# A change to a kernel

A Trainium2 kernel in raw Bass. Each change is traced through the code before it is run; then its result is given, and at the end why.

## The inputs

From the reference program:

~~~python
D_MODEL = 1024
BATCH = 1
SEQ = 256
DEPTH = 2
HEAD_DIM = 64
MOBA_HEADS = 8
SWA_HEADS = 8
SWA_KV_HEADS = 2
MOBA_WIDTH = MOBA_HEADS * HEAD_DIM
SWA_WIDTH = SWA_HEADS * HEAD_DIM
SWA_KV_WIDTH = SWA_KV_HEADS * HEAD_DIM
MIX_WIDTH = MOBA_WIDTH + SWA_WIDTH
IN_WIDTH = 3 * MOBA_WIDTH + SWA_WIDTH + 2 * SWA_KV_WIDTH
MOBA_BLOCK = 256
MOBA_TOPK = 3
MOBA_Q_CHUNK = 32
SWA_WINDOW = 128
D_FF = -(-8 * D_MODEL // (3 * 256)) * 256
ROPE_THETA = 10000.0
EPS = 1e-6
NEG_INF = -1e30
SPLIT_OFFSETS = [MOBA_WIDTH, 2 * MOBA_WIDTH, 3 * MOBA_WIDTH,
                 3 * MOBA_WIDTH + SWA_WIDTH, 3 * MOBA_WIDTH + SWA_WIDTH + SWA_KV_WIDTH]
kernel_name = "hymba_moba_swa_sink_sandwich_trunk"
_drawn_inputs = setup_inputs
def setup_inputs(seed: int = 0) -> dict:
    key = jax.random.key(seed)
    ks = jax.random.split(key, 16)
    f32 = jnp.float32
    def nrm(k, shape, scale):
        return jax.random.normal(k, shape, f32) * scale
    def gain(k, width):
        return 1.0 + 0.05 * jax.random.normal(k, (DEPTH, width), f32)
    return {
        "x": jax.random.normal(ks[0], (BATCH, SEQ, D_MODEL), f32),
        "w_in": nrm(ks[1], (DEPTH, D_MODEL, IN_WIDTH), D_MODEL ** -0.5),
        "b_in": nrm(ks[2], (DEPTH, IN_WIDTH), 0.02),
        "w_out": nrm(ks[3], (DEPTH, MIX_WIDTH, D_MODEL), MIX_WIDTH ** -0.5),
        "g_attn_pre": gain(ks[4], D_MODEL),
        "g_attn_post": gain(ks[5], D_MODEL),
        "g_moba_out": gain(ks[6], MOBA_WIDTH),
        "g_swa_out": gain(ks[7], SWA_WIDTH),
        "attn_sinks": nrm(ks[8], (DEPTH, SWA_HEADS), 0.5),
        "g_ffn_pre": gain(ks[9], D_MODEL),
        "g_ffn_post": gain(ks[10], D_MODEL),
        "w_gate": nrm(ks[11], (DEPTH, D_MODEL, D_FF), D_MODEL ** -0.5),
        "w_up": nrm(ks[12], (DEPTH, D_MODEL, D_FF), D_MODEL ** -0.5),
        "w_down": nrm(ks[13], (DEPTH, D_FF, D_MODEL), D_FF ** -0.5),
    }
def setup_inputs(seed=0):
    import zlib
    import numpy as np
    out = dict(_drawn_inputs(seed))
    spreads = {}
    factors = {'attn_sinks': 3.348}
    for name, (base, spread) in spreads.items():
        noise = np.random.default_rng([zlib.crc32(name.encode()), seed]).standard_normal(out[name].shape)
        drawn = base * np.exp(spread * noise) if base else spread * noise
        out[name] = __import__('jax').numpy.asarray(drawn.astype(out[name].dtype))
    for name, factor in factors.items():
        out[name] = (out[name] * factor).astype(out[name].dtype)
    return out
~~~

## The kernel

This version passes the check below. Parts that the changes do not touch are left out, as marked.

~~~python
from contextlib import ExitStack
import concourse.bass as bass
from concourse import mybir
F32 = mybir.dt.float32
F32R = mybir.dt.float32r
BF16 = mybir.dt.bfloat16
ACT = mybir.ActivationFunctionType
ALU = mybir.AluOpType
AX = mybir.AxisListType
P = 128
D = 1024
T = 2
SEQ = P * T
HEAD = 64
HEADS = 8
GROUP = HEADS * HEAD
KV = 2 * HEAD
IN = 4 * GROUP + 2 * KV
FF = 2816
BANK = 512
# ... lines 21 to 23 left out
MOBA, SWA = 0, 1
BLOCK = 2048
BLOCKS = [("in", 0, 8, 3 * GROUP + GROUP, 256)]
# ... lines 27 to 29 left out
BLOCKS += [("out", k, 4, col, BANK) for k in (4, 0) for col in (0, BANK)]
FIRST_FFN = len(BLOCKS)
FFN_CHUNKS = -(-FF // BANK)
for c in range(FF // BANK):
    BLOCKS += [(m, k, 4, c * BANK, BANK) for m in ("gate", "up") for k in (0, 4)]
LAST = FFN_CHUNKS - 1
LAST_COLS = FF - LAST * BANK
# ... lines 37 to 72 stand in the diff
def completes(b, t):
    m, k0, nk, col, n = BLOCKS[b]
    if m in ("down", "raw", "sum"):
        return [("down", t, c) for c in range(2)] if k0 + nk == KF else []
    if m == "out":
        return [("out", t, col // BANK)] if k0 == 0 else []
    if k0 + nk < D // P:
# ... lines 80 to 82 left out
class Order:
    def __init__(self, names):
        self.names = list(names)
        self.at = {n: i for i, n in enumerate(self.names)}
        self.n = len(self.names)
        self.said = 0
    def tick(self, name):
        assert self.names[self.said % self.n] == name, (self.names[self.said % self.n], name)
        self.said += 1
    def before(self, L, name):
        return L * self.n + self.at[name]
    def done(self, L, name):
        return L * self.n + self.at[name] + 1
HOLDS = [[] for _ in range(8)]
# ... lines 97 to 123 left out
BANK_OF = {name: b for b in range(8) for name in HOLDS[b]}
def trunk(nc, x_in, b_in, g_attn_pre, g_attn_post, g_moba, g_swa, sinks_in,
          g_ffn_pre, g_ffn_post, w_blocks, cos_in, sin_in, xT_first_in, xT_second_in, out):
    depth = b_in.shape[0]
    with ExitStack() as ctx:
        def sb(name, shape, dt=F32):
            return ctx.enter_context(nc.sbuf_tensor(name, shape, dt))
        def sem(name):
# ... lines 132 to 138 stand in the diff
        gain_a = gains[:, 0:D]
        gain_ffn = gains[:, D:2 * D]
        bias = gain_ffn.rearrange("p (a n) -> p a n", a=2)
        gain_b = sb("gain_b", [P, D])
        work = sb("work", [P, 11, BANK])
# ... lines 144 to 151 left out
        work_row = work[:].rearrange("p a n -> p (a n)")
# ... lines 153 to 160 left out
        with ExitStack() as mixers:
            def mixer_sb(name, shape):
                return mixers.enter_context(nc.sbuf_tensor(name, shape, F32))
# ... lines 164 to 173 stand in the diff
        ident = sb("ident", [P, P])
        masks = sb("masks", [P, 4, P], BF16)
        cos = sb("cos", [P, T, HEAD // 2])
        sin = sb("sin", [P, T, HEAD // 2])
        sinks = sb("sinks", [P, 2, 4])
        neg_max = sb("neg_max", [P, 2, T, 2, 4])
        row_sum = sb("row_sum", [P, 2, T, 2, 4])
# ... lines 181 to 205 left out
        raw_in = [sem(f"raw_in{r}") for r in range(RAW)]
# ... lines 207 to 209 left out
        hi_ready = sem("hi_ready")
        lo_ready = sem("lo_ready")
        block_used = sem("block_used")
        full = [sem(f"full{b}") for b in range(8)]
        drained = [sem(f"drained{b}") for b in range(8)]
        hiT_ready = sem("hiT_ready")
        x_ready = sem("x_ready")
        rows_ready = sem("rows_ready")
# ... lines 218 to 235 left out
        crossed_in = [sem(f"crossed_in{t}") for t in range(T)]
        f_hi_ready = sem("f_hi_ready")
        last_silu_ready = sem("last_silu_ready")
        f_lo_ready = sem("f_lo_ready")
# ... lines 240 to 246 stand in the diff
        joined = sem("joined")
        m1_kept = sem("m1_kept")
# ... lines 249 to 255 stand in the diff
        SQ_Y = Order([(ph, t, c) for ph, t in tiles for c in range(2)])
        groups = [(SWA, 0), (SWA, 1), (MOBA, 0), (MOBA, 1)]
        O_READY, R_O, O_SCALED = (Order(groups) for _ in range(3))
        later = [(1, 1), (2, 0), (2, 1), (3, 0), (3, 1)]
        turns = [(0, 0), (1, 0), (0, 1)] + later
        def turned(L, key):
            return len(turns) * L + turns.index(key) + 1
# ... lines 263 to 270 left out
        def transposed(name):
            if name[0] == "ht":
                return actT, 4 * name[3], 4, name[2]
            return actT, 4 * name[1], 4, name[2]
        def f_blocks(c):
            return min(4, KF - 4 * c)
        def f_count(L, c):
            return L * FFN_CHUNKS + c + 1
        def f_view(c, t):
            return crossed[t][:, 0:f_blocks(c) * P].rearrange("p (i k b) -> p k i b", i=4, b=32)
# ... lines 281 to 297 stand in the diff
            return f_odd(c, t, 1) if c < FAST_CHUNKS and t == 1 else f_view(c, t)
        def sums_of(n):
            return sums[n % SUMS]
        def sums_done(L, n):
            return L * FAST + n + 1
        def early_cols(b, p):
            n = BLOCKS[b][4]
            return slice(EARLY[b][p][0] * n, EARLY[b][p][1] * n)
        def tokens(t):
            return slice(t * P, (t + 1) * P)
        def broadcast(row, width):
            return row.rearrange("(a n) -> a n", a=1).broadcast_to([P, width])
        block = ctx.enter_context(nc.Block())
        @block.sync
        def _(sp):
            def place_free(sem, count):
# ... lines 314 to 325 stand in the diff
                sp.dma_start(bias[:, ci % 2, 0:n], broadcast(b_in[L, col:col + n], n)).then_inc(bias_in[ci % 2], 16)
            def load_sinks(L):
                sp.dma_start(sinks[:].rearrange("p j i -> p (j i)"), broadcast(sinks_in[L], HEADS)
                             ).then_inc(sinks_loaded, 16)
            def projected(L, ci, t):
                name = ("proj", ci, t)
                place_free(drained[BANK_OF[name]], HELD[BANK_OF[name]].done(L, name) + 1)
            def load_part(b, p):
                cols = early_cols(b, p)
                sp.dma_start(raw[:, b, cols], w_blocks[0, b, :, cols]).then_inc(part_in.get((b, p), raw_in[b]), 16)
# ... lines 336 to 350 left out
            for L in range(depth):
                for b in LOADED[RAW + 1:]:
                    load_block(L, b)
                    if b == 6:
                        place_free(rows_ready, ROWS.done(L, (0, 1)))
                        sp.dma_start(gain_a[:, 0:GROUP], broadcast(g_moba[L], GROUP)).then_inc(gain_a_in, 16)
                        sp.dma_start(gain_a[:, GROUP:D], broadcast(g_swa[L], GROUP)).then_inc(gain_a_in, 16)
                        sp.dma_start(gain_b[:], broadcast(g_attn_post[L], D)).then_inc(gain_b_in, 16)
# ... lines 359 to 367 left out
                    if b == 15:
                        projected(L, 4, 1)
                        sp.dma_start(gain_ffn, broadcast(g_ffn_pre[L], D)).then_inc(gain_ffn_in, 16)
                    if b == 24:
                        place_free(x_ready, X_READY.done(L, (0, 1)))
# ... lines 373 to 379 stand in the diff
                    load_sinks(following)
                    for b in range(RAW + 1):
                        load_block(following, b)
            sp.wait_ge(x_ready, X_READY.done(depth - 1, (1, 0)))
            sp.dma_start(out[0, tokens(0), :], x[:, 0, :]).then_inc(out_done, 16)
            for c in range(2):
                sp.wait_ge(half_ready, c + 1)
                cols = slice(c * BANK, (c + 1) * BANK)
                sp.dma_start(out[0, tokens(1), cols], x[:, 1, cols]).then_inc(out_done, 16)
            sp.wait_ge(out_done, 16 * 3)
        @block.gpsimd
        def _(pool):
            for b in range(8):
                pool.sem_inc(drained[b], 1)
            pool.sem_inc(block_used, USED.n)
            for t in range(T):
                for half in range(2):
# ... lines 397 to 399 left out
                    pool.sem_inc(drained[b], 1)
# ... lines 401 to 403 left out
                pool.sem_inc(rows_ready, 1)
# ... lines 405 to 416 left out
            PER_LAYER = 12
            n_step = [0]
            def link(L, ins):
                n_step[0] += 1
                ins.then_inc(pool_step, 1)
                pool.wait_ge(pool_step, n_step[0])
            def rms_x(L, ph, t):
                pool.wait_ge(squares_x, SQ_X.done(L, (ph, t)))
                nc.gpsimd.tensor_tensor(ss_x[:, t:t + 1], ss_x[:, t:t + 1], eps, ALU.add).then_inc(eps_added, 1)
# ... lines 426 to 429 left out
            def rms_y(L, ph, t):
                pool.wait_ge(squares_y, SQ_Y.done(L, (ph, t, 0)))
                add = nc.gpsimd.tensor_tensor(ss_y[:, t, 0:1], ss_y[:, t, 0:1], eps, ALU.add)
                if (L, ph, t) == (depth - 1, 1, 1):
                    add.then_inc(last_eps_ready, 1)
# ... lines 435 to 444 left out
            def rms_o(L, g, t):
                b = BANK_OF["pv", g, t]
                pool.wait_ge(drained[b], HELD[b].done(L, ("pv", g, t)) + 1)
# ... lines 448 to 451 left out
            def exchange(L, c, t):
                pool.wait_ge(squares_ready[t], f_count(L, c))
                if L or c:
                    pool.wait_ge(f_lo_ready, F_PARTS.before(L, (c, t)) - 1)
                if 0 < c <= FAST_CHUNKS:
                    pool.wait_ge(s_added, FAST_CHUNKS * L + c)
                n = 32 * f_blocks(c)
                for i in range(4):
                    for j in range(4):
# ... lines 461 to 487 stand in the diff
            for L in range(depth):
                rms_o(L, SWA, 0)
                rms_o(L, SWA, 1)
                rms_o(L, MOBA, 0)
                rms_o(L, MOBA, 1)
                rms_y(L, 0, 0)
# ... lines 494 to 507 stand in the diff
                if L < depth - 1:
                    rms_x(L + 1, 0, 0)
                rms_y(L, 1, 1)
                if L < depth - 1:
                    rms_x(L + 1, 0, 1)
                assert n_step[0] == (L + 1) * PER_LAYER - 2 * (L == depth - 1), n_step
        @block.scalar
        def _(act):
            def hi(L, b, wait=True):
                m, k0 = BLOCKS[b][0:2]
# ... lines 518 to 525 stand in the diff
                elif completes(last % NB, T - 1):
                    name = completes(last, T - 1)[-1]
                    act.wait_ge(full[BANK_OF[name]], HELD[BANK_OF[name]].done(L, name))
# ... lines 529 to 539 stand in the diff
                nc.scalar.activation(w["h"][:, b, cols], raw[:, b, cols], ACT.Copy
                                     ).then_inc(hi_part.get((b, p), hi_ready), 1)
            def hiT_early(t, k0, k1):
                if k0 == 0:
                    act.wait_ge(xT_in_done[t], 16)
                for k in range(k0, k1):
                    nc.scalar.activation(actT["h"][:, k, tokens(t)], xT[t][:, k, :], ACT.Copy, scale=gT[:, k:k + 1]
                                         ).then_inc(hiT_first[t], 1)
            def after(L, b):
                for c in freed_by(b):
                    hi(L, c)
            def hiT(L, name):
                b = BANK_OF[name]
                dst, k, nk, t = transposed(name)
                act.wait_ge(full[b], HELD[b].done(L, name))
# ... lines 555 to 558 left out
            def hi_f(L, c, t):
                act.wait_ge(crossed_in[t], f_count(L, c))
                nc.scalar.activation(f_part("h", c, t), f_from(c, t), ACT.Copy).then_inc(f_hi_ready, 1)
                F_PARTS.tick((c, t))
            def hi_s(L, c):
                act.wait_ge(s_added, FAST_CHUNKS * L + c + 1)
                nc.scalar.activation(s_tiles("h", c), s_raw.rearrange("p s k n -> p (s k) n"), ACT.Copy
                                     ).then_inc(s_hi_ready, 1)
            def keep_m1(L):
                act.wait_ge(block_used, USED.done(L, FIRST_LATE - 2) + USED.n)
                nc.scalar.activation(m1_sum, products[0][:], ACT.Copy).then_inc(m1_kept, 1)
# ... lines 570 to 574 left out
            def sum_y(L, ph, t, halves=(0, 1)):
                for c in halves:
                    name = ("down" if ph else "out", t, c)
                    b = BANK_OF[name]
                    act.wait_ge(full[b], HELD[b].done(L, name))
# ... lines 580 to 582 left out
            def keep_qk(L, ci, t):
                b = BANK_OF["qk", ci, t]
                act.wait_ge(full[b], HELD[b].done(L, ("qk", ci, t)))
                dst = (kT[SWA], qT[SWA], kT[MOBA], qT[MOBA])[ci]
                n = dst.shape[1]
                nc.scalar.activation(dst[:, :, tokens(t)], bank[b][:, 0:n * P].rearrange("p (i n) -> p i n", i=n),
                                     ACT.Copy).then_inc(drained[b], 1)
            def exps(L, g, r):
                t, pairs = ROUNDS[r]
                keys = P * (t + 1)
                for j in range(2):
                    b = BANK_OF["scores", g, r, j]
                    act.wait_ge(max_ready, MAX.done(L, (g, r, j)))
                    if (g, r) not in ((SWA, 0), (MOBA, 2)):
                        pg, pr = rounds[rounds.index((g, r)) - 1]
                        act.wait_ge(full[4 + j], HELD[4 + j].done(L, ("pt", pg, pr, j)))
# ... lines 599 to 603 left out
                    last.then_inc(drained[b], 1)
            def keep_probsT(L, g, r):
                for j in range(2):
                    b = BANK_OF["pt", g, r, j]
                    act.wait_ge(full[b], HELD[b].done(L, ("pt", g, r, j)))
                    if (g, r) not in ((SWA, 0), (MOBA, 2)):
# ... lines 610 to 612 left out
                        else:
                            act.wait_ge(full[7], HELD[7].done(L, ("pv", pg, ROUNDS[pr][0])))
                    nc.scalar.activation(probsT[g, r][:, j, :], bank[b][:], ACT.Copy).then_inc(drained[b], 1)
# ... lines 616 to 619 left out
            def sum_o(L, g, t):
                b = BANK_OF["pv", g, t]
                act.wait_ge(o_ready, O_READY.done(L, (g, t)))
                nc.scalar.activation(bank[b][:], o[t], ACT.Square, scale=GROUP ** -0.5, accum_out=ss_o[:, t:t + 1]
                                     ).then_inc(drained[b], 1)
            def silus(L, c, t):
# ... lines 626 to 628 left out
                act.wait_ge(full[b], HELD[b].done(L, name))
                if c == 0:
                    act.wait_ge(rstd_x_ready, R_X.done(L, (1, t)))
                else:
                    bu = BANK_OF["up", c - 1, t]
                    act.wait_ge(drained[bu], HELD[bu].done(L, ("up", c - 1, t)) + 1)
                nc.scalar.activation(silu[t][:, 0:n], bank[b][:, 0:n], ACT.Silu, scale=rstd_x[:, t:t + 1]
                                     ).then_inc(drained[b] if c < LAST else last_silu_ready, 1)
# ... lines 637 to 651 left out
            act.wait_ge(full[BANK_OF["proj", 0, 0]], HELD[BANK_OF["proj", 0, 0]].done(0, ("proj", 0, 0)))
            sum_x(0, 0, 1)
            for L in range(depth):
# ... lines 655 to 726 left out
                for c in range(1, FFN_CHUNKS):
# ... lines 728 to 732 left out
                    if c < FFN_CHUNKS - 1:
                        after(L, b + 2)
                        hi_f(L, c - 1, 0)
                        hi_f(L, c - 1, 1)
# ... lines 737 to 751 stand in the diff
                    act.wait_ge(x_ready, X_READY.done(L, (1, 0)))
                    sum_x(L + 1, 0, 0)
                    hiT(L + 1, ("ht", 0, 0, 0))
# ... lines 755 to 758 left out
                if L < depth - 1:
                    hi(L + 1, 3)
                    act.wait_ge(x_ready, X_READY.done(L, (1, 1)))
# ... lines 762 to 768 stand in the diff
                ins.then_inc(dve_step, 1)
                dve.wait_ge(dve_step, n_step[0])
            def lo(L, b):
# ... lines 772 to 784 stand in the diff
            def lo_early(b, p):
                cols = early_cols(b, p)
                if (b, p) in hi_part:
                    dve.wait_ge(hi_part[b, p], 1)
                else:
                    dve.wait_ge(hi_ready, b + 1)
                nc.vector.tensor_tensor(w["l"][:, b, cols], raw[:, b, cols], w["h"][:, b, cols].bitcast(F32),
                                        ALU.subtract).then_inc(lo_part.get((b, p), lo_ready), 1)
# ... lines 793 to 798 left out
            def loT(L, name):
                b = BANK_OF[name]
                dst, k, nk, t = transposed(name)
                dve.wait_ge(hiT_ready, HIT.done(L, name))
                nc.vector.tensor_tensor(dst["l"][:, k:k + nk, tokens(t)],
                                        bank[b][:, 0:nk * P].rearrange("p (k n) -> p k n", k=nk),
                                        dst["h"][:, k:k + nk, tokens(t)].bitcast(F32), ALU.subtract
                                        ).then_inc(drained[b], 1)
            def scale_rows(L, ph, t):
# ... lines 808 to 812 left out
                nc.vector.tensor_tensor(y[t].rearrange("p a n -> p (a n)"), x[:, t, :], gain, ALU.mult
                                        ).then_inc(rows_ready, 1)
                ROWS.tick((ph, t))
            def project(L, ci, t):
# ... lines 817 to 822 left out
                dve.wait_ge(full[b], HELD[b].done(L, ("proj", ci, t)))
                dst = v[MOBA][:, t, :] if ci == 4 else stage
# ... lines 825 to 830 left out
                nc.vector.scalar_tensor_tensor(dst[:, 0:n], bank[b][:, 0:n], rstd_x[:, t:t + 1],
                                               bias[:, ci % 2, 0:n], ALU.mult, ALU.add).then_inc(drained[b], 1)
                if ci < 4:
                    rotate(L, ci, t, n)
            def rotate(L, ci, t, n):
# ... lines 836 to 840 left out
                if (ci, t) in ((2, 1), (3, 0), (3, 1)):
                    past = {(2, 1): (1, 0), (3, 0): (1, 1), (3, 1): (2, 0)}[ci, t]
                    held = BANK_OF[("qk", *past)]
                    dve.wait_ge(full[held], HELD[held].done(L, ("qk", *past)))
                dve.wait_ge(drained[b], HELD[b].done(L, ("proj", ci, t)) + 1)
# ... lines 846 to 853 left out
                dst = roped[ci, t][:, 0:n].rearrange("p (i j d) -> p j i d", j=2, d=HEAD)
                nc.vector.tensor_tensor(dst[:, :, :, 0:half], straight[:, :, :, 0:half], crossed[:, :, :, half:HEAD],
                                        ALU.subtract)
                nc.vector.tensor_tensor(dst[:, :, :, half:HEAD], straight[:, :, :, half:HEAD], crossed[:, :, :, 0:half],
                                        ALU.add).then_inc(rotated, 1)
            def maxima(L, g, r):
# ... lines 860 to 870 left out
                for j in range(2):
                    b = BANK_OF["scores", g, r, j]
                    dve.wait_ge(full[b], HELD[b].done(L, ("scores", g, r, j)))
# ... lines 874 to 885 left out
            def normalise(L, g, t):
                b = BANK_OF["pv", g, t]
                sums = row_sum[:, g, t, :, :].rearrange("p j i -> p (j i)")
                dve.wait_ge(full[b], HELD[b].done(L, ("pv", g, t)))
# ... lines 890 to 905 left out
            def scale_y(L, ph, t):
                for c in range(2):
# ... lines 908 to 916 left out
                    nc.vector.tensor_tensor(y[t][:, c, :], bank[b][:], gain_b[:, c * BANK:(c + 1) * BANK], ALU.mult
                                            ).then_inc(drained[b], 1)
            def update_x(L, ph, t):
                b = BANK_OF["down" if ph else "out", t, 1]
                dve.wait_ge(drained[b], HELD[b].done(L, ("down" if ph else "out", t, 1)) + 1)
                dve.wait_ge(rstd_y_ready, R_Y.done(L, (ph, t)))
                nc.vector.scalar_tensor_tensor(x[:, t, :], y[t].rearrange("p a n -> p (a n)"), rstd_y[:, t:t + 1],
                                               x[:, t, :], ALU.mult, ALU.add).then_inc(x_ready, 1)
                X_READY.tick((ph, t))
            def finish_x():
                name = ("down", 1, 1)
                b = BANK_OF[name]
                dve.wait_ge(drained[b], HELD[b].done(depth - 1, name) + 1)
                dve.wait_ge(rstd_y_ready, R_Y.done(depth - 1, (1, 1)))
                for c in range(2):
                    cols = slice(c * BANK, (c + 1) * BANK)
                    nc.vector.scalar_tensor_tensor(x[:, 1, cols], y[1][:, c, :], rstd_y[:, 1:2], x[:, 1, cols],
                                                   ALU.mult, ALU.add).then_inc(half_ready, 1)
            def swiglu(L, c, t):
# ... lines 936 to 938 left out
                dve.wait_ge(full[b], HELD[b].done(L, name))
                if c < LAST:
                    bg = BANK_OF["gate", c, t]
                    dve.wait_ge(drained[bg], HELD[bg].done(L, ("gate", c, t)) + 1)
                else:
                    dve.wait_ge(last_silu_ready, T * L + t + 1)
                if c:
                    dve.wait_ge(squares_ready[t], f_count(L, c - 1))
                up = bank[b][:, 0:n] if c < LAST else bank[b][:, n:2 * n]
                nc.vector.scalar_tensor_tensor(f[t][:, 0:n], up, rstd_x[:, t:t + 1], silu[t][:, 0:n],
                                               ALU.mult, ALU.mult).then_inc(drained[b], 1)
            def squares_f(L, c, t):
# ... lines 951 to 953 left out
                dve.wait_ge(drained[b], HELD[b].done(L, name) + 1)
                if L or c:
                    dve.wait_ge(crossed_in[t], f_count(L, c) - 1)
# ... lines 957 to 959 left out
            def lo_f(L, c, t):
                dve.wait_ge(f_hi_ready, F_PARTS.done(L, (c, t)))
                nc.vector.tensor_tensor(f_part("l", c, t), f_from(c, t), f_part("h", c, t).bitcast(F32), ALU.subtract
                                        ).then_inc(f_lo_ready, 1)
            def add_s(L, c):
                for t in range(T):
                    dve.wait_ge(crossed_in[t], f_count(L, c))
                if L or c:
                    dve.wait_ge(s_lo_ready, FAST_CHUNKS * L + c)
# ... lines 969 to 971 left out
                nc.vector.tensor_tensor(s3, a11, a21, ALU.subtract)
                link(L, nc.vector.tensor_tensor(s1, a21, a22, ALU.add))
                link(L, nc.vector.tensor_tensor(s2, s1, a11, ALU.subtract))
                nc.vector.tensor_tensor(s4, a12, s2, ALU.subtract).then_inc(s_added, 1)
            def lo_s(L, c):
# ... lines 977 to 982 stand in the diff
            def join_first(L):
                _, m6, m5, _ = products
                dve.wait_ge(m1_kept, L + 1)
                join(L, 0, 0, m1_sum)
                dve.wait_ge(products_full, 3 * L + 1)
                link(L, nc.vector.tensor_tensor(u2, m1_sum, m6[:], ALU.add))
                dve.wait_ge(products_full, 3 * L + 2)
                link(L, nc.vector.tensor_tensor(u4, u2, m5[:], ALU.subtract))
                join(L, 0, 1, u4)
# ... lines 992 to 1013 left out
            for L in range(depth):
# ... lines 1015 to 1094 left out
                swiglu(L, 0, 1)
                after(L, 16)
                squares_f(L, 0, 1)
# ... lines 1098 to 1103 stand in the diff
                    if c < FFN_CHUNKS - 1:
                        if c <= FAST_CHUNKS:
                            add_s(L, c - 1)
                        lo_f(L, c - 1, 0)
                        lo_f(L, c - 1, 1)
                    swiglu(L, c, 0)
                    swiglu(L, c, 1)
                    if c < FFN_CHUNKS - 1:
                        squares_f(L, c, 0)
                    after(L, end)
                    if c < FFN_CHUNKS - 1:
# ... lines 1115 to 1133 stand in the diff
                    dve.wait_ge(x_ready, X_READY.done(L, (1, 0)))
                    scale_rows(L + 1, 0, 0)
                    lo(L + 1, 0)
# ... lines 1137 to 1149 left out
        def _(pe):
            def claim(L, name):
                b = BANK_OF[name]
                HELD[b].tick(name)
                pe.wait_ge(drained[b], HELD[b].before(L, name) + 1)
                return bank[b]
            def landed(L, name):
                b = BANK_OF[name]
                pe.wait_ge(drained[b], HELD[b].done(L, name) + 1)
            def multiply(L, t, b, halves=(0, 1), asks=None, apart=False):
                m, k0, nk, col, n = BLOCKS[b]
                first = b == FIRST_DOWN if m == "down" else k0 == (4 if m == "out" else 0)
                final = completes(b, t)
                if m == "in":
                    names = [("proj", (b + 1) // 2, t)]
                elif m == "down":
                    names = [("down", t, c) for c in range(2)]
                elif m == "out":
                    names = [("out", t, col // BANK)]
                else:
                    names = [(m, col // BANK, t)]
                if halves[0] == 0:
                    if t == 0 if asks is None else asks:
                        pe.wait_ge(lo_ready, L * NB + b + 1)
                    if first:
                        for name in names:
                            claim(L, name)
                if m == "down":
                    left = {s: f_tiles(s, k0 // 4, t)[:, k0 % 4:k0 % 4 + nk, :] for s in "hl"}
# ... lines 1179 to 1185 stand in the diff
                    steps.sort(key=lambda step: names.index(step[3]))
                for at, (k, s, r, name) in enumerate(steps):
                    c = name[2] if m == "down" else 0
                    if apart and at % (len(steps) // 2) == 0:
                        pe.wait_ge(joined, 4 * L + 1 + c)
                    ins = nc.tensor.matmul(bank[BANK_OF[name]][:, 0:n], left[s][:, k, :],
                                           right[r][:, k, c * BANK:c * BANK + n],
                                           start=first and k == 0 and (s, r) == ("h", "h"),
                                           stop=(name in final and k == nk - 1 or halves == (0,) and b == FIRST_LATE
                                                 ) and (s, r) == ("l", "h"), skip_group_check=b >= FIRST_LATE and (b, halves, c) != (FIRST_LATE, (0,), 1))
                    if name in final and k == nk - 1 and (s, r) == ("l", "h"):
                        ins.then_inc(full[BANK_OF[name]], 1)
                if t == T - 1 and halves[-1] == 1 and not final:
                    ins.then_inc(block_used, 1)
                    USED.tick(b)
                return ins
            def product(out_, left, right, first, last):
                for s, r in (("h", "h"), ("h", "l"), ("l", "h")):
                    ins = nc.tensor.matmul(out_[:], left[s], right[r], start=first and (s, r) == ("h", "h"),
                                           stop=last and (s, r) == ("l", "h"))
# ... lines 1206 to 1220 stand in the diff
                product(m1, a11, b11, first, last)
                product(x12, s4, b22, False, last)
                product(x11, a12, b21, False, last).then_inc(block_used, 1)
                USED.tick(b)
                pe.wait_ge(lo_ready, L * NB + b + 2)
                ends = [product(m6, s2, t2, first, last), product(m5, s1, t1, first, last),
                        product(m7, s3, t3, first, last)]
# ... lines 1228 to 1230 left out
                product(x21, a22, t4, False, last).then_inc(block_used, 1)
                USED.tick(b + 1)
            def early(b, t, p, *products, last=False):
                name = ("proj", b, t)
                nk, n = BLOCKS[b][2], BLOCKS[b][4]
                right = {s: w[s][:, b, :].rearrange("p (k n) -> p k n", k=nk) for s in "hl"}
                for s, r in products:
                    if (b, p) in hi_part:
                        pe.wait_ge((lo_part if r == "l" else hi_part)[b, p], 1)
                    else:
                        pe.wait_ge(lo_ready if r == "l" else hi_ready, b + 1)
                    for k in range(*EARLY[b][p]):
                        first = k == 0 and (s, r) == ("h", "h")
# ... lines 1244 to 1254 left out
            def transpose(L, name, src, n):
# ... lines 1256 to 1258 left out
                ins.then_inc(full[BANK_OF[name]], 1)
            def rows(L, ph, t):
                pe.wait_ge(rows_ready, ROWS.done(L, (ph, t)))
# ... lines 1262 to 1286 left out
            def values(L, g, r, j):
# ... lines 1288 to 1296 left out
                for n, i in enumerate(pairs):
                    h = 4 * j + i
                    cols = slice(h * HEAD, (h + 1) * HEAD) if g == MOBA else slice(j * HEAD, (j + 1) * HEAD)
                    for kb in range(blocks):
                        at = (n * blocks + kb) * P
# ... lines 1302 to 1320 left out
            hh, hl, lh = ("h", "h"), ("h", "l"), ("l", "h")
            warm(15)
            for t in range(T):
# ... lines 1324 to 1326 left out
                early(0, t, 3, hh, lh, hl, last=True).then_inc(full[BANK_OF["proj", 0, t]], 1)
# ... lines 1328 to 1334 left out
            early(1, 1, 1, hl).then_inc(block_used, 1)
            USED.tick(1)
            pe.wait_ge(const_ready, 8)
            for L in range(depth):
# ... lines 1339 to 1451 left out
                for c in range(1, FFN_CHUNKS):
                    b = FIRST_FFN + 4 * c
                    for q in range(2 if c == FFN_CHUNKS - 1 else 4):
# ... lines 1455 to 1463 stand in the diff
                f_landed(L, FFN_CHUNKS - 2, 0)
                multiply(L, 0, FIRST_LATE + 1)
                multiply(L, 0, FIRST_LATE + 2)
                f_landed(L, FFN_CHUNKS - 1, 0)
                multiply(L, 0, FIRST_LATE + 3)
# ... lines 1469 to 1477 left out
def kernel(**inputs):
# ... lines 1479 to 1490 left out
    for b, at in enumerate(LOADED):
        m, k, nk, col, n = BLOCKS[at]
# ... lines 1493 to 1500 left out
    gains = arrays["g_attn_pre"][0].reshape(D // P, P).T
# ... lines 1502 to 1509 left out
~~~

## The check

Each version is built for the chip and then run in the instruction-level simulator with its race detector on. The run must end, and the outputs must be finite and agree with the reference within bounds. A version can fail by a data race, a semaphore race, a deadlock, NaN or inf, wrong values, a read of memory that it has not written, or a refusal by the build. The simulator fills memory that was never written with NaN and refuses most reads of bytes that still belong to an earlier tile.

## Change 1, to the kernel above

~~~diff
--- before.py
+++ after.py
@@ -37,36 +37,34 @@
 BLOCKS += [("both", k, 4, LAST * BANK, BANK) for k in (0, 4)]
 FIRST_DOWN = len(BLOCKS)
 KF = FF // P
-FAST = 6
+FAST = 4
 FAST_CHUNKS = FAST // 2
-BLOCKS += [("down", 2 * FAST, 2, 0, D)]
-for k in range(0, 2 * FAST, 2):
-    BLOCKS += [("raw", k, 2, 0, D), ("sum", k, 2, 0, D)]
-BLOCKS += [("down", k, 2, 0, D) for k in range(2 * FAST + 2, KF, 2)]
+RAW_AT = []
+for n in range(FAST):
+    if n < FAST - 1:
+        BLOCKS += [("down", 2 * (FAST + n), 2, 0, D)]
+    RAW_AT += [len(BLOCKS)]
+    BLOCKS += [("raw", 2 * n, 2, 0, D), ("sum", 2 * n, 2, 0, D)]
+FIRST_LATE = len(BLOCKS)
+BLOCKS += [("down", k, 2, 0, D) for k in range(4 * FAST - 2, KF, 2)]
 NB = len(BLOCKS)
-FIRST_RAW = FIRST_DOWN + 1
-FIRST_LATE = FIRST_RAW + 2 * FAST
 LOADED = [b for b in range(NB) if BLOCKS[b][0] != "sum"]
 NL = len(LOADED)
 PROJ_COLS = [(4 * GROUP, 256), (3 * GROUP, BANK), (GROUP, BANK), (0, BANK), (2 * GROUP, BANK)]
 EARLY = {0: ((0, 2), (2, 4), (4, 6), (6, 8)), 1: ((0, 2), (2, 4))}
 RAW = 3
 SLOTS = 4
-SUMS = 3
-SKIP_AT = 26
-assert NB % SLOTS == 0
-def slot(b):
-    return b % SLOTS
+SUMS = 2
+def slot(L, b):
+    return (L * NB + b) % SLOTS
 def before(b):
     return b - SLOTS
-def raw_slot(b):
-    n = LOADED.index(b)
-    return n % RAW if n < SKIP_AT else (n - NL) % RAW
-def raw_before(b):
-    n = LOADED.index(b) - 1
-    while raw_slot(LOADED[n]) != raw_slot(b):
-        n -= 1
-    return LOADED[n]
+def load_count(L, b):
+    return L * NL + LOADED.index(b)
+def raw_slot(L, b):
+    return load_count(L, b) % RAW
+def raw_done(L, b):
+    return (load_count(L, b) // RAW + 1) * 16
 def freed_by(b):
     needs = [max(before(x) for x in range(c + 1)) for c in range(NB)]
     return [c for c in range(NB) if needs[c] == b]
@@ -132,7 +130,7 @@
             return ctx.enter_context(nc.semaphore(name))
         x = sb("x", [P, T, D])
         actT = {s: sb("actT_" + s, [P, D // P, SEQ], F32R) for s in "hl"}
-        fT = {s: sb("fT_" + s, [P, 40, P], F32R) for s in "hl"}
+        fT = {s: sb("fT_" + s, [P, 36, P], F32R) for s in "hl"}
         raw = sb("raw", [P, RAW, BLOCK])
         w = {s: sb("w_" + s, [P, SLOTS, BLOCK], F32R) for s in "hl"}
         gains = sb("gains", [P, 2 * D])
@@ -164,10 +162,8 @@
             v = {MOBA: mixer_sb("v_moba", [P, T, GROUP]), SWA: mixer_sb("v_swa", [P, T, KV])}
             qT = {g: mixer_sb(f"qT_{g}", [P, 4, SEQ]) for g in (MOBA, SWA)}
             kT = {MOBA: mixer_sb("kT_0", [P, 4, SEQ]), SWA: mixer_sb("kT_1", [P, 1, SEQ])}
-        sums_own = sb("sums_own", [P, 2, 2 * BANK])
-        fX = {s: sb("fX_" + s, [P, 10, P], F32R) for s in "hl"}
-        sums = [sums_own[:], gains[:].rearrange("p (a n) -> p a n", a=2),
-                work_row[:, 0:4 * BANK].rearrange("p (a n) -> p a n", a=2)]
+        fX = {s: sb("fX_" + s, [P, 18, P], F32R) for s in "hl"}
+        sums = [gains[:].rearrange("p (a n) -> p a n", a=2), work_row[:, 0:4 * BANK].rearrange("p (a n) -> p a n", a=2)]
         m1_sum = rope_tmp
         u4, u2, u3, u7 = (work[:, q, :] for q in (0, 2, 3, 2))
         s_raw = work_row[:, 0:2 * BANK].rearrange("p (s k n) -> p s k n", s=4, k=2)
@@ -240,7 +236,6 @@
         s_added = sem("s_added")
         s_hi_ready = sem("s_hi_ready")
         s_lo_ready = sem("s_lo_ready")
-        sums_step = sem("sums_step")
         sums_ready = sem("sums_ready")
         products_full = sem("products_full")
         second_begun = sem("second_begun")
@@ -249,7 +244,6 @@
         pool_step = sem("pool_step")
         dve_step = sem("dve_step")
         HELD = [Order(names) for names in HOLDS]
-        RAW_IN = [Order([b for b in LOADED if raw_slot(b) == n]) for n in range(RAW)]
         USED = Order([b for b in range(NB) if not completes(b, T - 1)])
         tiles = [(ph, t) for ph in range(2) for t in range(T)]
         X_READY, ROWS, SQ_X, R_X, R_Y = (Order(tiles) for _ in range(5))
@@ -281,17 +275,16 @@
         def f_odd(c, t, u):
             return crossed[t].rearrange("p (i k u b) -> p u k i b", i=4, u=2, b=32)[:, u]
         def f_tiles(s, c, t):
-            if c < FAST_CHUNKS and t == 0:
-                return fT[s][:, 4 * c:4 * c + 4, :]
-            if c < FAST_CHUNKS - 1:
-                return fT[s][:, 4 * FAST_CHUNKS + 2 * c:, :][:, 0:2, :]
-            if c == FAST_CHUNKS - 1:
-                return fX[s][:, 8:10, :]
+            if c < FAST_CHUNKS:
+                return fT[s][:, 14 * c + 4 * t:14 * c + 4 + 2 * t, :]
             if c == FAST_CHUNKS:
-                return fT[s][:, 32:40, :].rearrange("p (k t) n -> p t k n", t=2)[:, t]
-            return actT[s][:, 4 * (c - 4):4 * (c - 4) + f_blocks(c), tokens(t)]
+                return fT[s][:, 28 + 4 * t:32 + 4 * t, :]
+            if c < LAST:
+                at = 8 * (c - FAST_CHUNKS - 1) + 4 * t
+                return fX[s][:, at:at + 4, :]
+            return actT[s][:, 0:f_blocks(c), tokens(t)]
         def s_tiles(s, c):
-            return fX[s][:, 0:8, :] if c == FAST_CHUNKS - 1 else fT[s][:, 16 + 8 * c:24 + 8 * c, :]
+            return fT[s][:, 14 * c + 6:14 * c + 14, :]
         def f_part(s, c, t):
             return f_tiles(s, c, t).rearrange("p k (i b) -> p k i b", b=32)
         def f_from(c, t):
@@ -314,12 +307,12 @@
                 sp.wait_ge(sem, count)
                 sp.sem_inc(places_free, 1)
             def load_block(L, b, wait=True):
-                r = raw_slot(b)
+                r = raw_slot(L, b)
                 if wait:
-                    past_L, past = (L, raw_before(b)) if raw_before(b) < b else (L - 1, raw_before(b))
-                    place_free(lo_ready, past_L * NB + past + 1)
-                    if BLOCKS[past][0] == "raw":
-                        place_free(sums_ready, sums_done(past_L, BLOCKS[past][1] // 2))
+                    past_L, past = divmod(load_count(L, b) - RAW, NL)
+                    place_free(lo_ready, past_L * NB + LOADED[past] + 1)
+                    if BLOCKS[LOADED[past]][0] == "raw":
+                        place_free(sums_ready, sums_done(past_L, BLOCKS[LOADED[past]][1] // 2))
                 sp.dma_start(raw[:, r, :], w_blocks[L, LOADED.index(b)]).then_inc(raw_in[r], 16)
             def load_bias(L, ci):
                 col, n = PROJ_COLS[ci]
@@ -373,7 +366,7 @@
                         sp.dma_start(gain_b[:], broadcast(g_ffn_post[L], D)).then_inc(gain_b_in, 16)
                 if L < depth - 1:
                     following = L + 1
-                    place_free(rows_ready, ROWS.done(L, (1, 1)))
+                    place_free(lo_ready, L * NB + RAW_AT[2] + 2)
                     sp.dma_start(gain_a, broadcast(g_attn_pre[following], D)).then_inc(gain_a_in, 16)
                     load_bias(following, 0)
                     load_bias(following, 1)
@@ -461,27 +454,6 @@
                         ins = nc.gpsimd.tensor_copy(crossed[t][32 * j:32 * j + 32, i * n:(i + 1) * n],
                                                     squares[t][32 * i:32 * i + 32, j * n:(j + 1) * n])
                 ins.then_inc(crossed_in[t], 1)
-            def add_squares(L, n):
-                b = FIRST_RAW + 2 * n
-                r = raw_slot(b)
-                dst = sums_of(n)
-                b12, b11, b22, b21 = (raw[:, r, q * BANK:(q + 1) * BANK] for q in range(4))
-                pool.wait_ge(raw_in[r], RAW_IN[r].done(L, b) * 16)
-                if n >= SUMS:
-                    pool.wait_ge(lo_ready, L * NB + b + 2 - 2 * SUMS)
-                if n == 2:
-                    pool.wait_ge(s_lo_ready, FAST_CHUNKS * (L + 1))
-                    pool.wait_ge(drained[BANK_OF["both", LAST, 1]],
-                                 HELD[BANK_OF["both", LAST, 1]].done(L, ("both", LAST, 1)) + 1)
-                nc.gpsimd.tensor_tensor(dst[:, 0, :].rearrange("p (a n) -> p a n", a=2),
-                                        raw[:, r, BANK:3 * BANK].rearrange("p (a n) -> p a n", a=2),
-                                        b12.unsqueeze(1).broadcast_to([P, 2, BANK]), ALU.subtract
-                                        ).then_inc(sums_step, 1)
-                pool.wait_ge(sums_step, 2 * (L * FAST + n) + 1)
-                nc.gpsimd.tensor_tensor(dst[:, 1, 0:BANK], dst[:, 0, BANK:2 * BANK], b11, ALU.add).then_inc(sums_step, 1)
-                pool.wait_ge(sums_step, 2 * (L * FAST + n) + 2)
-                nc.gpsimd.tensor_tensor(dst[:, 1, BANK:2 * BANK], b21, dst[:, 1, 0:BANK], ALU.subtract
-                                        ).then_inc(sums_ready, 1)
             pool.wait_ge(const_ready, 8)
             rms_x(0, 0, 0)
             rms_x(0, 0, 1)
@@ -494,14 +466,7 @@
                 rms_x(L, 1, 0)
                 rms_y(L, 0, 1)
                 rms_x(L, 1, 1)
-                for c in range(FFN_CHUNKS - 2):
-                    for t in range(T):
-                        exchange(L, c, t)
-                pool.wait_ge(crossed_in[T - 1], f_count(L, FFN_CHUNKS - 3))
-                for n in range(FAST):
-                    add_squares(L, n)
-                    pool.wait_ge(sums_ready, sums_done(L, n))
-                for c in (FFN_CHUNKS - 2, FFN_CHUNKS - 1):
+                for c in range(FFN_CHUNKS):
                     for t in range(T):
                         exchange(L, c, t)
                 rms_y(L, 1, 0)
@@ -518,8 +483,8 @@
                 if m == "sum":
                     act.wait_ge(sums_ready, sums_done(L, k0 // 2))
                 else:
-                    r = raw_slot(b)
-                    act.wait_ge(raw_in[r], RAW_IN[r].done(L, b) * 16)
+                    r = raw_slot(L, b)
+                    act.wait_ge(raw_in[r], raw_done(L, b))
                 last = before(b)
                 if last < 0 and completes(last % NB, T - 1):
                     pass
@@ -529,11 +494,11 @@
                 elif wait:
                     act.wait_ge(block_used, USED.done(L, last % NB) + (USED.n if last >= 0 else 0))
                 if m == "sum":
-                    nc.scalar.activation(w["h"][:, slot(b), :].rearrange("p (a n) -> p a n", a=2), sums_of(k0 // 2),
+                    nc.scalar.activation(w["h"][:, slot(L, b), :].rearrange("p (a n) -> p a n", a=2), sums_of(k0 // 2),
                                          ACT.Copy).then_inc(hi_ready, 1)
                 else:
                     at = BANK if m == "raw" else 0
-                    nc.scalar.activation(w["h"][:, slot(b), at:], raw[:, r, at:], ACT.Copy).then_inc(hi_ready, 1)
+                    nc.scalar.activation(w["h"][:, slot(L, b), at:], raw[:, r, at:], ACT.Copy).then_inc(hi_ready, 1)
             def hi_early(b, p):
                 cols = early_cols(b, p)
                 act.wait_ge(part_in.get((b, p), raw_in[b]), 16)
@@ -737,15 +702,16 @@
                         if c <= FAST_CHUNKS:
                             hi_s(L, c - 1)
                         after(L, b + 3)
-                for b in range(FIRST_DOWN, NB - 4):
-                    if b == FIRST_LATE - 2:
+                hi_f(L, FFN_CHUNKS - 2, 0)
+                after(L, FIRST_DOWN)
+                hi_f(L, FFN_CHUNKS - 2, 1)
+                for b in range(FIRST_DOWN + 1, NB - 4):
+                    if b == RAW_AT[FAST - 1]:
                         keep_m1(L)
                     after(L, b)
-                    if b == NB - 8:
-                        hi_f(L, FFN_CHUNKS - 2, 0)
-                hi_f(L, FFN_CHUNKS - 2, 1)
-                hi_f(L, FFN_CHUNKS - 1, 0)
-                hi_f(L, FFN_CHUNKS - 1, 1)
+                    if b == RAW_AT[1]:
+                        hi_f(L, FFN_CHUNKS - 1, 0)
+                        hi_f(L, FFN_CHUNKS - 1, 1)
                 sum_y(L, 1, 0)
                 if L < depth - 1:
                     hi(L + 1, 0)
@@ -762,7 +728,7 @@
                     sum_x(L + 1, 0, 1)
         @block.vector
         def _(dve):
-            PER_LAYER = 14 + 2 * FAST_CHUNKS + 4
+            PER_LAYER = 14 + 2 * FAST_CHUNKS + 2 * FAST + 4
             n_step = [0]
             def link(L, ins):
                 n_step[0] += 1
@@ -772,13 +738,13 @@
                 dve.wait_ge(hi_ready, L * NB + b + 1)
                 m, k0 = BLOCKS[b][0:2]
                 if m == "sum":
-                    low, high = (w[s][:, slot(b), :].rearrange("p (a n) -> p a n", a=2) for s in "lh")
+                    low, high = (w[s][:, slot(L, b), :].rearrange("p (a n) -> p a n", a=2) for s in "lh")
                     nc.vector.tensor_tensor(low, sums_of(k0 // 2), high.bitcast(F32), ALU.subtract
                                             ).then_inc(lo_ready, 1)
                 else:
                     at = BANK if m == "raw" else 0
-                    nc.vector.tensor_tensor(w["l"][:, slot(b), at:], raw[:, raw_slot(b), at:],
-                                            w["h"][:, slot(b), at:].bitcast(F32), ALU.subtract).then_inc(lo_ready, 1)
+                    nc.vector.tensor_tensor(w["l"][:, slot(L, b), at:], raw[:, raw_slot(L, b), at:],
+                                            w["h"][:, slot(L, b), at:].bitcast(F32), ALU.subtract).then_inc(lo_ready, 1)
             def after(L, b):
                 for c in freed_by(b):
                     lo(L, c)
@@ -977,6 +943,18 @@
                 dve.wait_ge(s_hi_ready, FAST_CHUNKS * L + c + 1)
                 nc.vector.tensor_tensor(s_tiles("l", c), s_raw.rearrange("p s k n -> p (s k) n"),
                                         s_tiles("h", c).bitcast(F32), ALU.subtract).then_inc(s_lo_ready, 1)
+            def add_squares(L, n):
+                b = RAW_AT[n]
+                r = raw_slot(L, b)
+                dst = sums_of(n)
+                b12, b11, b22, b21 = (raw[:, r, q * BANK:(q + 1) * BANK] for q in range(4))
+                dve.wait_ge(raw_in[r], raw_done(L, b))
+                link(L, nc.vector.tensor_tensor(dst[:, 0, :].rearrange("p (a n) -> p a n", a=2),
+                                                raw[:, r, BANK:3 * BANK].rearrange("p (a n) -> p a n", a=2),
+                                                b12.unsqueeze(1).broadcast_to([P, 2, BANK]), ALU.subtract))
+                link(L, nc.vector.tensor_tensor(dst[:, 1, 0:BANK], dst[:, 0, BANK:2 * BANK], b11, ALU.add))
+                nc.vector.tensor_tensor(dst[:, 1, BANK:2 * BANK], b21, dst[:, 1, 0:BANK], ALU.subtract
+                                        ).then_inc(sums_ready, 1)
             def join(L, t, c, what):
                 x = bank[BANK_OF["down", t, c]]
                 nc.vector.tensor_tensor(x[:], x[:], what, ALU.add).then_inc(joined, 1)
@@ -1098,6 +1076,8 @@
                 for c in range(1, FFN_CHUNKS):
                     b = FIRST_FFN + 4 * c
                     end = b + (1 if c == FFN_CHUNKS - 1 else 3)
+                    if c == FFN_CHUNKS - 1:
+                        add_squares(L, 0)
                     after(L, b)
                     for q in range(b + 1, end):
                         after(L, q)
@@ -1115,19 +1095,29 @@
                         squares_f(L, c, 1)
                     if c <= FAST_CHUNKS:
                         lo_s(L, c - 1)
-                for b in range(FIRST_DOWN, NB - 7):
-                    after(L, b)
+                first, second, third, fourth = RAW_AT
+                add_squares(L, 1)
                 lo_f(L, FFN_CHUNKS - 2, 0)
                 squares_f(L, FFN_CHUNKS - 1, 0)
-                join_first(L)
-                after(L, NB - 7)
-                after(L, NB - 6)
+                after(L, FIRST_DOWN)
                 lo_f(L, FFN_CHUNKS - 2, 1)
                 squares_f(L, FFN_CHUNKS - 1, 1)
-                after(L, NB - 5)
+                after(L, first)
+                add_squares(L, 2)
+                after(L, first + 1)
+                after(L, first + 2)
+                after(L, second)
+                add_squares(L, 3)
                 lo_f(L, FFN_CHUNKS - 1, 0)
+                lo_f(L, FFN_CHUNKS - 1, 1)
+                after(L, second + 1)
+                after(L, second + 2)
+                after(L, third)
+                after(L, third + 1)
+                join_first(L)
+                after(L, fourth)
+                after(L, fourth + 1)
                 join_second(L)
-                lo_f(L, FFN_CHUNKS - 1, 1)
                 scale_y(L, 1, 0)
                 update_x(L, 1, 0)
                 if L < depth - 1:
@@ -1179,7 +1169,7 @@
                 else:
                     left = {s: actT[s][:, k0:k0 + nk, tokens(t)] for s in "hl"}
                 n = min(n, BANK)
-                right = {s: w[s][:, slot(b), :].rearrange("p (k n) -> p k n", k=nk) for s in "hl"}
+                right = {s: w[s][:, slot(L, b), :].rearrange("p (k n) -> p k n", k=nk) for s in "hl"}
                 steps = [(k, s, r, name) for k in range(halves[0] * nk // 2, (halves[-1] + 1) * nk // 2)
                          for s, r in (("h", "h"), ("h", "l"), ("l", "h")) for name in names]
                 if final or apart:
@@ -1206,15 +1196,15 @@
                 return ins
             def squares(L, n):
                 c, k = n // 2, n % 2
-                b = FIRST_RAW + 2 * n
+                b = RAW_AT[n]
                 first, last = n == 0, n == FAST - 1
                 m1, m6, m5, m7 = products
                 x11, x12, x21 = (bank[BANK_OF["down", t, q]] for t, q in ((0, 0), (0, 1), (1, 0)))
                 a11, a12 = ({s: f_tiles(s, c, 0)[:, 2 * k + u, :] for s in "hl"} for u in range(2))
                 a22 = {s: f_tiles(s, c, 1)[:, k, :] for s in "hl"}
                 s1, s3, s2, s4 = ({s: s_tiles(s, c)[:, 2 * q + k, :] for s in "hl"} for q in range(4))
-                b11, b22, b21 = ({s: w[s][:, slot(b), q * BANK:(q + 1) * BANK] for s in "hl"} for q in range(1, 4))
-                t1, t3, t2, t4 = ({s: w[s][:, slot(b + 1), q * BANK:(q + 1) * BANK] for s in "hl"} for q in range(4))
+                b11, b22, b21 = ({s: w[s][:, slot(L, b), q * BANK:(q + 1) * BANK] for s in "hl"} for q in range(1, 4))
+                t1, t3, t2, t4 = ({s: w[s][:, slot(L, b + 1), q * BANK:(q + 1) * BANK] for s in "hl"} for q in range(4))
                 pe.wait_ge(f_lo_ready, F_PARTS.done(L, (c, 1)))
                 pe.wait_ge(s_lo_ready, FAST_CHUNKS * L + c + 1)
                 pe.wait_ge(lo_ready, L * NB + b + 1)
@@ -1455,9 +1445,10 @@
                         multiply(L, 0, b + q)
                         multiply(L, 1, b + q)
                 f_landed(L, FFN_CHUNKS - 3, T - 1)
-                multiply(L, 0, FIRST_DOWN)
-                multiply(L, 1, FIRST_DOWN)
                 for n in range(FAST):
+                    if n < FAST - 1:
+                        multiply(L, 0, RAW_AT[n] - 1)
+                        multiply(L, 1, RAW_AT[n] - 1)
                     squares(L, n)
                 multiply(L, 1, FIRST_LATE, (0,), asks=True).then_inc(second_begun, 1)
                 multiply(L, 0, FIRST_LATE, asks=False, apart=True)
~~~

### Trace

1. The hunks in order.
 - Block table: `FAST` 6→4, raw/sum pairs interleaved with down blocks, `RAW_AT`, `SUMS` 3→2, layer-aware `slot` and `raw_slot`.
 - Buffers: `fT` 40→36 tiles, `sums_own` gone, `fX` 10→18 tiles, `sums` over `gains` and `work_row`.
 - Semaphores: `sums_step` and `RAW_IN` gone.
 - `f_tiles` and `s_tiles`: new places.
 - SP: `load_block` waits by load count, and the gain reload waits on `lo_ready`.
 - Pool: `add_squares` removed, exchanges in one loop.
 - ACT: `hi` slots, order of `hi_f`.
 - DVE: `add_squares` added, new tail order, `PER_LAYER`.
 - PE: slots, down blocks between the squares.

2. Table. `FIRST_FFN` is 13, fixed by `("proj", (b + 1) // 2, t)` (in blocks 0..8) and four out blocks. The gate/up blocks are 13..32, both 33..34, `FIRST_DOWN` 35. Then 35 down k8, 36 raw0, 37 sum0, 38 down k10, 39 raw1, 40 sum1, 41 down k12, 42 raw2, 43 sum2, 44 raw3, 45 sum3, 46..49 down k14..k20. `FIRST_LATE` = 46, `NB` = 50, `NL` = 46, `RAW_AT` = [36, 39, 42, 44]. Raw covers k 0..7 and down 8..21, so all 22 are covered once. Only block 49 satisfies `k0 + nk == KF`.

3. Does dropping `assert NB % SLOTS == 0` leave a wrong slot? `slot(L, b)` counts 50L+b modulo 4. Block 0 of layer 1 is 50, slot 2, and its predecessor four back is global 46, slot 2. `hi` waits `USED.done(L, last % NB)` for exactly 46. Block 3 follows 49, which takes the `pass` arm. That arm also served the last block before; ACT's preceding lines are left out, but `hi(L + 1, 3)` stands in the tail after the last `sum_y` region. Early layer 0 code uses `w[s][:, b, :]`, equal to slot(0, b). The slots agree.

4. Raw slots. Load indices: 35→35, 36→36, 38→37, 39→38, 41→39, 42→40, 44→41, 46→42, up to 49→45. Layer 1 block 0 is load 46, slot 1, and waits on load 43 (block 47). Load 39 replaces raw0: `place_free(lo_ready, ...)` for 36, and `sums_ready` for n=0. Load 41 replaces raw1 and load 43 replaces raw2, each with both waits. `raw_done` gives 16 times the loads into that slot: load 38 is slot 2, 13th load, 208. No later load can be in flight on that semaphore before its reader passes, so no mixed count.

5. DVE order against blocks. `freed_by(b)` is b+4. At c=4 `after(L, 32)` does lo 36. At c=5: `add_squares(L, 0)`, lo 37, both `swiglu`, lo 38. Tail: add 1, `lo_f`(4,0), `squares_f`(5,0), lo 39, `lo_f`(4,1), `squares_f`(5,1), lo 40, add 2, lo 41, 42, 43, add 3, `lo_f`(5,0) and (5,1), lo 44, 45, 46, 47, `join_first`, lo 48, 49, `join_second`. Each block occurs once, in order. ACT does hi 39 through 49 likewise, with `keep_m1` at b=44, whose wait names `FIRST_LATE - 2` = 44.

6. Can these wait in a ring?
 - Add 0 needs load 36, which needs lo 33, done at c=4.
 - Add 1 needs lo 35, also done. Add 2 needs lo 38 and add 3 needs lo 39 and sums 1, all earlier on DVE.
 - hi 37 waits sums 0, issued before lo 37 on DVE. hi 43 waits sums 2, ahead of lo 43.
 - `hi_f`(5,·) follows hi 43, which needs block 39 used, and PE `squares(1)` needs lo 40, done before add 2. `lo_f`(5,0) follows lo 43.
 - `keep_m1` needs raw3 used, needing lo 44. `join_first` needs products of `squares(3)`, needing lo 45, already issued. hi 48 and 49 need blocks 44 and 45, which precede the joined waits on PE.
 No ring.

7. Pool exchanges. `exchange(4, 0)` waits for `f_lo_ready` 12L+7, that is `lo_f`(3,0); `exchange(5, 0)` waits 12L+9, `lo_f`(4,0), ahead of `squares_f`(5,0) on DVE. For c=1,2 the `s_added` waits 2L+1 and 2L+2 match `add_s` at c ≤ 2. `F_PARTS` ticks stay (4,0),(4,1),(5,0),(5,1).

8. Sum buffers. Add 2 rewrites `gains` after lo 37, and lo 37 waited for hi 37. Add 3 rewrites `work_row` after lo 40. `join_first` writes u2 and u4 there after lo 45. Is work 0..3 live at add 1? `s_raw` was last read by `lo_s` at c=2, with its ACT reader ordered by `s_hi_ready`. The old Pool version waited for the last `swiglu` before this area; add 1 now stands after both swiglus on DVE. `f`, `squares` and `crossed` were in use in the old version while that area was already written with no wait, which suggests they lie elsewhere; the view lines are left out. `gains` as pre-norm gain was read by `scale_rows` earlier on DVE.

9. Reload of `gains`: `lo_ready` ≥ 50L+44 means lo 43 is done, the last reader of sums[0]; hi 43 came before it. The bias loads follow in SP's program behind that wait.

10. Links. The Trainium skill says DVE's drain does not make a read-after-write safe. The two dependent steps of `add_squares` go through `link`, which waits. Four calls add 8, equal to `2 * FAST`. The third inc is `sums_ready`, awaited by hi. Operands are SBUF fp32 with a zero-step broadcast source, legal for VectorE. t2 = t3+b11 and t4 = b21−t2 are unchanged.

11. Tiles. c=0: 0..3, 4..5, sums 6..13. c=1: 14..17, 18..19, 20..27. c=2: 28..31, 32..35; 36 exactly. `fX`: c=3 0..7, c=4 8..15, within 18. c=5 uses `actT[s][:, 0:2, tokens(t)]`; `hi_f`(5,t) follows `swiglu`, which waited `full` of both for that t, so PE has finished reading those tokens.

12. Does `fX` overlay the closed `mixers` stack beyond its size? Mixers hold 4096+1024+8192+4096+1024 = 18432 bytes. Old: 8192+10240 = 18432. New: 2·18·512 = 18432. `ident` and later tensors keep their places relative to the start of the mixers. Chunks 3 and 4 are read by PE to blocks 46..48. The next layer's writes into qT, kT and v follow `full` of a layer L+1 projection, and the Trainium skill says matmuls complete in program order. PE's last lines are left out; the printed ones put these down blocks inside layer L.

13. PE groups. Block 35 claims and starts all four down banks. 38 and 41 accumulate with no start or stop, before `squares(3)` sets its stops. k8, k10 → chunk 2 halves; k12 → chunk 3, landed by `f_landed(L, 3, 1)`. `USED` ticks 35, 36, 37, 38, …, 45 match the table's order.

14. Weighing. No printed line gives a fault. The riskiest new access is the longer life of `fX` over the mixers' memory, closed by PE order and the projection's `full` wait; next is `add_squares(L, 1)` over the silu area, closed by its place after both `swiglu` calls together with the `link` wait behind its first step. Unseen views of `fT` or `work` are the remaining doubt. The forecast is a pass.

Verdict before the run: it passes the check (chance of passing: 85 in 100).

### Result

The version passed the check. It also gave the right result on a Trainium2 chip.

## Why change 1 passed

A near version failed with a data race:

~~~text
RaceCondition: Single-core race (core 0)
READ(sin) without proper synchronization with prior op WRITE(kT_1) which is Activation instruction #41, but this READ is only synchronized with Activation instructions through #29.
Prior Instruction I-1069 : ACT Activation wait:S[full6]>=4 out=[dt.float32@kT_1_set+128:[[256, 128], [1, 128]]] in=[dt.float32@bank6_set:[[512, 128], [1, 128]], 0, 1, 0] func=ActivationFunctionType.Copy  update:S[drained6]++1
Current Instruction I-1877 : DVE TensorTensor wait:S[drained1]>=2 out=[dt.float32@work_set+5120:[[5632, 128], [1, 512]]] in=[dt.float32@work_set:[[5632, 128], [1, 512]], dt.float32@sin_set+32:[[64, 128], [0, 8], [0, 2], [1, 32]]] op=AluOpType.mult 
~~~

From that version to this one:

~~~diff
--- before.py
+++ after.py
@@ -163,5 +163,5 @@
             qT = {g: mixer_sb(f"qT_{g}", [P, 4, SEQ]) for g in (MOBA, SWA)}
             kT = {MOBA: mixer_sb("kT_0", [P, 4, SEQ]), SWA: mixer_sb("kT_1", [P, 1, SEQ])}
-        fX = {s: sb("fX_" + s, [P, 16, P], F32R) for s in "hl"}
+        fX = {s: sb("fX_" + s, [P, 18, P], F32R) for s in "hl"}
         sums = [gains[:].rearrange("p (a n) -> p a n", a=2), work_row[:, 0:4 * BANK].rearrange("p (a n) -> p a n", a=2)]
         m1_sum = rope_tmp
~~~

The weakest place is the memory that `fX` takes over. The `mixers` stack closes before `fX` is allocated, so `fX` and everything after it start where `v`, `qT` and `kT` lie. Those hold 4096 + 1024 + 8192 + 4096 + 1024 = 18432 bytes per partition. `[P, 18, P]` twice in four-byte elements is also 18432, as `sums_own` (8192) plus the old `fX` (10240) was. `ident`, `masks`, `cos` and `sin` therefore start past the end of the mixers.

`f_tiles` uses only tiles 0 to 15 of `fX`; the last two are padding. With 16 tiles the two tensors take 16384 bytes, and the four constants, 512 + 1024 + 256 + 256 = 2048 bytes, slide over the end of `kT_0` and all of `kT_1`. `sin` then covers bytes 18176 to 18431, inside the second half of `kT_1`, which begins at 17920. That is the pair the message names: `kT_1_set+128` written by ACT, `sin_set+32` read by DVE in a rotation. No wait orders the two, since `sin` is a constant that should never be overwritten. The only line that differs is the `fX` shape.

The deciding rule, that a closed stack's bytes are handed out again, comes from the code's nesting, and the message confirms it.

The trace in hindsight. The forecast was right. Step 12 decided it: both `fX` sizes and the mixers' 18432 bytes recount correctly, and it states that `ident` and later tensors keep their places. It did not mention that tiles 16 and 17 are never used and serve only as padding.

Step 1 lists `RAW_IN` among the semaphores; it was a list of `Order` objects, and only `sums_step` was a semaphore. Step 8 is false as worded in one place: "already written with no wait". The old `add_squares` had, under `if n == 2:`, waits on `s_lo_ready` and on `drained` of the last `both` bank. Neither waited for the exchanges of the last two chunks, which Pool issued afterwards, so the clause holds only in the sense that no wait covered those later uses of `squares` and `crossed`. Its inference about `f`, `squares` and `crossed` was a guess over left-out view lines, as was the "silu area" in step 14. Steps 3 and 12 also leaned on left-out ACT and PE lines. The pass shows no clash there in the simulator, and the chip's result was right.

To carry over. When a buffer allocated over a closed stack's memory is resized, add up its bytes against that stack, even where the extra tiles are never indexed: a shortfall moves the long-lived constants allocated after it onto the stack's buffers.
